# A modulated transformer block: Strassen-Winograd products, windowed attention, Fourier mixing, gated feed-forward

A Trainium2 kernel in Tile, and a series of changes to it. Each change is traced through the code, then its result is given.

The kernel normalises 1024 tokens, transposes them on the PE, modulates them, and forms the input projection as Strassen-Winograd products of fp32r high and low parts. Each pair of 128-column weight blocks has seven products, which accumulate in PSUM banks `X`, `Y` and `Z`; `evac` and `after` drain them into `s` tiles and DRAM scratch. The later modulation rows come in eight groups through `ada_load`, `ada_rows`, `ada_copy` and `ada_done`, woven between the products to fill waits. Later stages do windowed attention with context keys, a Fourier mix, the gated output projection and a convolutional feed-forward part. Eight `ps` banks and forty `s` slots are shared by tag, and each read waits for the writes of its tile; inside `tc.manual_schedule()` each engine takes its work in the order of the code.

## The inputs

The reference program's inputs, by name, type and shape:

~~~text
x: float32 [1, 1024, 1024]
c: float32 [1, 1024]
ctx: float32 [1, 256, 1024]
c_ctx: float32 [1024]
w_mod: float32 [1, 1024, 6144]
b_mod: float32 [1, 6144]
g_pre1: float32 [1, 1024]
g_post1: float32 [1, 1024]
g_pre2: float32 [1, 1024]
g_post2: float32 [1, 1024]
w_in: float32 [1, 1024, 3328]
sink: float32 [1, 8]
w_pa: float32 [1, 512, 1024]
w_pf: float32 [1, 512, 1024]
w_out: float32 [1, 1024, 1024]
w_up: float32 [1, 1024, 5632]
conv_w: float32 [1, 3, 2816]
conv_b: float32 [1, 2816]
w_down: float32 [1, 2816, 1024]
~~~

## The kernel

This version passes the check below. Parts that the changes do not touch are left out, as marked.

~~~python
import math
from contextlib import ExitStack
import numpy as np
import concourse.bass as bass
import concourse.tile as tile
from concourse import mybir
from concourse._compat import with_exitstack
F = mybir.dt.float32
R = mybir.dt.float32r
AF = mybir.ActivationFunctionType
ALU = mybir.AluOpType
AX = mybir.AxisListType
P = 128
D = 1024
S = 1024
L = 256
NT = S // P
KT = D // P
NH, NKV, HD, GRP = 8, 2, 64, 4
FF = 2816
NF = FF // P
EPS = 1e-6
SCALE = HD ** -0.5
Q0, K0, V0, F0, GA0, GF0 = 0, 512, 640, 768, 1280, 2304
NEG = -1e30
VC, VCC, VG1, VG2, VSH1, VSC1, VSH2, VSC2, VCB, VCW = 0, 8, 16, 24, 32, 40, 48, 56, 64, 86
VROWS = VCW + 3 * NF
def fbits(ap):
    return ap.bitcast(F)
@with_exitstack
def block_kernel(ctx: ExitStack, tc: tile.TileContext, t: dict, out: bass.AP, dbg: dict):
    nc = tc.nc
    PSUM = bass.MemoryType.PSUM
    def pool(name, bufs=1, side=None, space=None):
        kw = {}
        if side:
            kw["side"] = side
        if space:
            kw["space"] = space
        return tc.alloc_tile_pool(name=name, bufs=bufs, reuse_waits="tile", **kw) if space != bass.MemoryType.DRAM else tc.alloc_tile_pool(name=name, bufs=bufs, space=space)
# ... lines 41 to 43 left out
    def dscr(name, shape, dtype=F):
        return dram.tile(shape, dtype, tag=name, name=name)
    def s(name, dtype=F):
        return spool.tile([P, 512], dtype, tag="s", name=name, bufs=40)
# ... lines 48 to 50 left out
    def tt(out, a, b, op, eng=None):
        return (eng or nc.vector).tensor_tensor(out=out, in0=a, in1=b, op=op)
    def add(out, a, b, eng=None):
        return tt(out, a, b, ALU.add, eng)
    def sub(out, a, b, eng=None):
        return tt(out, a, b, ALU.subtract, eng)
    def mul(out, a, b, eng=None):
        return tt(out, a, b, ALU.mult, eng)
    def split(hi, lo, src, lo_eng=None):
        copy(hi, src)
        sub(lo, src, fbits(hi), lo_eng)
    def mm3(ps, a, b, start, stop):
        (ah, al), (bh, bl) = a, b
        nc.tensor.matmul(ps, ah, bh, start=start, stop=False, skip_group_check=True)
        nc.tensor.matmul(ps, ah, bl, start=False, stop=False, skip_group_check=True)
        nc.tensor.matmul(ps, al, bh, start=False, stop=stop, skip_group_check=True)
    ident = const.tile([P, P], F, name="ident")
    load(out=ident, in_=t["ident"])
    ones = const.tile([P, P], F, name="ones")
    nc.vector.memset(ones, 1.0)
    vec = const.tile([P, VROWS], F, name="vec")
    sv = const.tile([P, 16], F, name="sv")
    ax = const.tile([P, 2, KT], F, name="ax")
    sx = const.tile([P, 2, KT], F, name="sx")
    a2 = const.tile([P, KT], F, name="a2")
    s2 = const.tile([P, KT], F, name="s2")
# ... lines 77 to 84 left out
    def tiny(name, n, bufs=4, dtype=F):
        return small.tile([P, n], dtype, tag=f"ty{n}", name=name, bufs=bufs)
# ... lines 87 to 104 left out
        def one():
            add(v, parts[:, 0:1], parts[:, 1:2])
            nc.vector.tensor_scalar(out=v, in0=v, scalar1=1.0 / D, scalar2=EPS, op0=ALU.mult, op1=ALU.add)
            nc.scalar.activation(out=sq, in_=v, func=AF.Sqrt)
# ... lines 109 to 122 left out
    MOV = {"P1": "B11", "P2": "B21", "P3": "B22", "P4": "T4n", "P5": "T1", "P6": "T2", "P7": "T3"}
    OPS = ("B11", "B21", "T2", "T1", "T3", "T4n", "B22")
    def hb_tiles(hp, ops, n, ta="ha", tb="hb"):
        res = {}
        for o in ops:
            a = [hp.tile([P, 3, 512], R, tag=ta, name=f"{o}a{i}", bufs=n) for i in range(2)]
            b = [hp.tile([P, 1, 512], R, tag=tb, name=f"{o}b{i}", bufs=n) for i in range(2)]
            res[o] = list(zip(a, b))
        return res
    def hb_puts(hb, o, srcs, eng=None):
        for i, ks in ((0, slice(0, 3)), (1, slice(3, 4))):
            for c, src in srcs.items():
                split(*(x[i][:, :, c * P:(c + 1) * P] for x in hb[o]), src.rearrange("p (k n) -> p k n", k=4)[:, ks, :], eng)
    def hb_part(hb, o, cs, k0, k1, eng=None):
        for c, src in cs.items():
            for i, (a, b) in enumerate(((0, 3), (3, 4))):
# ... lines 139 to 142 left out
    def moving(hb):
        return {o: [[a[:, 0, :], a[:, 1, :], a[:, 2, :], b[:, 0, :]] for a, b in hb[o]] for o in hb}
    START = [(j, p) for p in ("P1", "P2", "P5", "P6", "P7") for j in range(3)] + [(0, "P4"), (0, "P3")]
    STA = {"P1": "A11", "P2": "A12", "P3": "S4", "P4": "A22", "P5": "S1", "P6": "S2", "P7": "S3"}
    BANK = {"P1": "X", "P6": "X", "P7": "X", "P4": "X", "P5": "Y", "P3": "Y", "P2": "Z"}
    FIRST = {"P1", "P5", "P2"}
# ... lines 149 to 156 left out
    def wino(pairs, items, psf, hooks, slots=False, seng=None):
        st = [dict() for _ in pairs]
        seng = seng or nc.gpsimd
        def ready(j):
            return isinstance(pairs[j][0], dict)
# ... lines 162 to 242 left out
        def at_item(k, *fns):
            due.setdefault(k, []).extend(fns)
# ... lines 245 to 252 left out
        def ahead(k):
# ... lines 254 to 269 left out
            for n, fn in ((4, do_lo), (5, do_hi)):
                for i in range(k + 1, min(k + n, m)):
                    if fn is do_lo and ("half", items[i][1]) not in st[items[i][0]] and items[i][1] not in st[items[i][0]]:
                        do_hi(*items[i])
                    fn(*items[i])
        def run2(k0, k1):
            for k in range(k0, k1):
                for h in hooks.get(k, ()):
# ... lines 278 to 294 left out
        def lead(k):
            for ahead, what in ((11, "l"), (5, "a"), (3, "c")):
                if 0 <= k + ahead < m:
                    j, p = items[k + ahead]
                    if what == "c":
                        do_conv(j, p)
                    elif ready(j):
                        if what == "l":
                            do_fetch(j, p)
                    elif j not in seen[what]:
                        seen[what].add(j)
                        if what == "l":
                            do_load(j)
                        else:
                            do_add(j, "S1")
                            do_add(j, "S3")
                            rest(j)
        def main(k):
# ... lines 313 to 315 left out
            after(k)
        def after(k):
            for fn in later.pop(k, ()):
                fn()
            if post.get(k):
                fn = post.pop(k)()
                if fn:
                    later.setdefault(k + 2, []).append(fn)
        def run(k0, k1):
            for k in range(k0, k1):
                for h in hooks.get(k, ()):
# ... lines 327 to 330 left out
            if k1 == m:
                after(m)
        def mm(k, ks=None):
            do_mm(*items[k], ks)
        def evac(k, late=False):
            post[k + 1] = do_evac(*items[k])
            if not late:
                after(k)
        def evac2(k):
            do_evac(*items[k])
        if slots:
            return run2, ahead, flush, due, do_load, do_conv, do_add, mm, evac2, st
        return run, lead, main, do_load, do_conv, do_add, mm, evac, after, st
    psA = pool("psA", 1, space=PSUM)
    def ps(name):
        return psA.tile([P, 512], F, tag="ps", name=name, bufs=8)
    for r0 in range(0, VROWS, P):
        nr = min(P, VROWS - r0)
        vt = s(f"vt{r0}")
        load(out=vt[:nr, :P], in_=t["vecs"][r0:r0 + nr, :])
        pv = ps(f"pv{r0}")
        nc.tensor.transpose(pv[:, :nr], vt[:nr, :P], ident[:nr, :nr])
        copy(vec[:, r0:r0 + nr], pv[:, :nr])
    nc.scalar.activation(out=sv, in_=vec[:, VC:VC + 16], func=AF.Sigmoid)
    nc.scalar.activation(out=small.tile([P, 1], F, name="warm"), in_=sv[:, 0:1], func=AF.Sqrt, scale=0.0)
    mul(sv, sv, vec[:, VC:VC + 16])
    hbp = pool("hb1", 1, side="right")
    hb = hb_tiles(hbp, ("B11", "T1"), 4, "ga", "gb")
    misc = pool("miscW", 1, side="left")
    sv32 = misc.tile([P, KT, 32], F, name="sv32")
    nc.vector.memset(sv32, 0.0)
    nc.vector.tensor_copy(sv32[:, :, 0:2], sv.rearrange("p (c k) -> p k c", c=2))
    sel = misc.tile([P, 2], F, name="sel")
    nc.vector.tensor_reduce(out=sel, in_=ident.rearrange("p (g c) -> p c g", g=4)[:, 0:2, :], op=ALU.add, axis=AX.X)
    x_in = t["x"]
    w_mod = t["w_mod"]
    hraw = {}
    def wm_load(k, c0):
        wm = misc.tile([P, 512], F, tag="wm", name=f"wm{c0}_{k}", bufs=6)
        load(out=wm, in_=w_mod[k * P:(k + 1) * P, c0:c0 + 512])
        return wm
    xs, wms = {}, {}
    junk = misc.tile([P, 512], F, tag="junk", name="junk")
    def x_load(tk):
        xs[tk] = [s(f"x{tk}{i}") for i in range(2)]
        for i in range(2):
            load(out=xs[tk][i], in_=x_in[tk * P:(tk + 1) * P, i * 512:(i + 1) * 512])
    def wm_quarter(a, q, k):
        load(out=a.rearrange("p (w c) -> p w c", w=2),
             in_=w_mod[k * P:(k + 1) * P, :2 * D].rearrange("p (w c) -> p w c", w=2)[:, :, q * 256:(q + 1) * 256])
    def wm_stage(q):
        for k in range(KT):
            i = q % 2 * 8 + k
            if i == 15:
                a = misc.tile([P, 512], F, tag="wm", name=f"wm{q}", bufs=6)
            else:
                if i % 3 == 0:
                    st_.append(hbp.tile([P, 3, 512], F, tag="ha", name=f"ws{q}{i}", bufs=10))
# ... lines 389 to 399 left out
    def x_norm(tk, fill=()):
        fill = list(fill)
        def between():
            if fill:
                fill.pop(0)()
        ss, nm = xss[tk], f"x{tk}"
        v, sq, r, n1 = (tiny(f"{n}{nm}", 2, 8) for n in ("v", "sq", "r", "n1"))
        add(v, ss[:, 0:4:2], ss[:, 1:4:2])
        nc.vector.tensor_scalar(out=v, in0=v, scalar1=1.0 / D, scalar2=EPS, op0=ALU.mult, op1=ALU.add)
        nc.scalar.activation(out=sq, in_=v, func=AF.Sqrt)
        between()
        nc.vector.reciprocal(out=r, in_=sq)
        mul(n1, r, r)
        mul(n1, n1, v)
        between()
        nc.vector.tensor_scalar(out=n1, in0=n1, scalar1=-0.5, scalar2=1.5, op0=ALU.mult, op1=ALU.add)
        mul(r, r, n1)
        for t_ in range(2):
            xr_[tk + t_] = r[:, t_:t_ + 1]
        for f in fill:
            f()
    def x_scale(tk, h, eng):
        if eng is None:
            nc.scalar.activation(out=xs[tk][h], in_=xs[tk][h], func=AF.Identity, scale=xr_[tk])
        else:
            eng.tensor_scalar(out=xs[tk][h], in0=xs[tk][h], scalar1=xr_[tk], scalar2=1.0, op0=ALU.mult, op1=ALU.mult)
    def affine(out, src, kh, eng, ks):
        for k in ks:
            a, b = ax[:, 0, kh * 4 + k:kh * 4 + k + 1], sx[:, 0, kh * 4 + k:kh * 4 + k + 1]
            o, i = out[:, k * P:(k + 1) * P], src[:, k * P:(k + 1) * P]
            if eng is None:
                nc.scalar.activation(out=o, in_=i, func=AF.Identity, scale=a, bias=b)
            else:
                eng.tensor_scalar(out=o, in0=i, scalar1=a, scalar2=b, op0=ALU.mult, op1=ALU.add)
    def x_turn(tk):
        pt[tk] = transpose8(xs[tk], ps, f"x{tk}")
    pt = {}
    def x_raw(tk):
        hraw[tk, 1] = s(f"hr{tk}1")
        copy(hraw[tk, 1], pt[tk][1])
    def x_first(tk, ks=range(4), kh=0, eng=None):
        if ks[0] == 0:
            hraw[tk, kh] = s(f"hr{tk}{kh}")
        affine(hraw[tk, kh], pt[tk][kh], kh, eng, ks)
    def x_second(tk, ks, eng):
        affine(hraw[tk, 1], hraw[tk, 1], 1, eng, ks)
    modp = {}
    sel0 = misc.tile([P, P], F, name="sel0")
    nc.vector.tensor_scalar_mul(sel0, ones, sel[:, 0:1])
    def mod_rows(q, ks):
        if ks[0] == 0:
            modp[q] = ps(f"mr{q}")
        for k in ks:
            g = k % 4 * 32
            nc.tensor.matmul(modp[q][g:g + 32, :], sv32[:, k, :], wms[q, k], start=k < 4, stop=k >= 4, skip_group_check=True)
    def mod_copy(q):
        rows = s(f"mc{q}")
        nc.vector.tensor_copy(rows, modp[q])
        modp[q] = rows
    def mod_turn(q):
        pm = ps(f"pm{q}")
        for i in range(4):
            nc.tensor.matmul(pm[:, 2 * i:2 * i + 2], modp[q][:, i * P:(i + 1) * P], sel, start=True, stop=True)
        modp[q] = pm
    def mod_vec(q):
        k0, ks = 2 * q, slice(2 * q, 2 * q + 2)
        for c in range(2):
            add(sx[:, c, ks], modp[q][:, c:4:2], vec[:, VSH1 + k0:VSH1 + k0 + 2])
            add(ax[:, c, ks], modp[q][:, 4 + c:8:2], vec[:, VSC1 + k0:VSC1 + k0 + 2])
            nc.vector.scalar_tensor_tensor(out=ax[:, c, ks], in0=ax[:, c, ks], scalar=1.0, in1=vec[:, VG1 + k0:VG1 + k0 + 2],
                                           op0=ALU.add, op1=ALU.mult)
    w_in = t["w_in"]
    ropet = [[misc.tile([P, 512], F, tag=f"rope{i}{h}", name=f"rope{i}{h}") for h in range(2)] for i in range(2)]
    def rope_load():
        for i in range(2):
            for h in range(2):
                load(out=ropet[i][h], in_=t["rope"][i, :, h * 512:(h + 1) * 512])
    SWAP = [(i + 16) % 32 for i in range(32)]
# ... lines 478 to 483 left out
    def raw_evac(post, name):
        def ev(q, pst, sn):
# ... lines 486 to 488 left out
            else:
                add(d, pst, sn)
            return lambda: post(q // 10 - 1, q % 10 - 1, d)
        return ev
    def rope_split(src, h, name, dst, r):
        sh = s(f"sh{name}")
        nc.vector.stream_shuffle(sh, src, SWAP)
        mul(sh, sh, ropet[1][h], nc.gpsimd)
        mul(src, src, ropet[0][h])
        add(src, src, sh, nc.gpsimd)
        def done():
            hi, lo = s(f"rh{name}", R), s(f"rl{name}", R)
            split(hi, lo, src)
            for d, part in zip(dst, (hi, lo)):
                store(out=d[r:r + P, h * 512:(h + 1) * 512], in_=fbits(part))
        return done
    def post_kv(m, h, d):
        if m == 0:
            return rope_split(d, h, f"k{h}", (kh_d, kl_d), 0)
        store(out=v_d[:, h * 512:(h + 1) * 512], in_=d)
    def post_q(j):
        def post(m, h, d):
            return rope_split(d, h, f"q{j + m}{h}", (qh_d, ql_d), (j + m) * P)
        return post
    def post_g(j):
        def post(m, h, d):
            nc.scalar.activation(out=d, in_=d, func=AF.Sigmoid)
            store(out=(sga_d, sgf_d)[m][j * P:(j + 1) * P, h * 512:(h + 1) * 512], in_=d)
        return post
    ft = {}
    def post_f(j):
        def post(m, h, d):
            ft[j + m, h] = d
        return post
    mov = moving(hb)
    def w_in_pair(c1, c2, post, nm):
        return (w_quads(w_in, c1, c2), raw_evac(post, nm), nm, mov, 4)
    def g_pair(j):
        return w_in_pair(GA0 + j * P, GF0 + j * P, post_g(j), f"g{j}")
# ... lines 528 to 532 left out
        if j in (2, 4):
            pairs.append(w_in_pair(Q0 + (j - 2) * P, Q0 + (j - 1) * P, post_q(j - 2), f"q{j - 2}"))
    pairs += [w_in_pair(F0 + j * P, F0 + (j + 1) * P, post_f(j), f"f{j}") for j in (0, 2)]
    pairs += [g_pair(j) for j in (6, 7)]
    items = wino_items(len(pairs), START)
    hooks = {}
    def at(k, *fns):
        hooks.setdefault(k, []).extend(fns)
    def gate_rows(i, h):
        def done(rows):
            pg = ps(f"pg{i}{h}")
            nc.tensor.matmul(pg, sel0, rows, start=True, stop=True)
            bt, gp = s(f"bt{i}{h}"), s(f"gp{i}{h}")
            load(out=bt, in_=t["rows"][2 * i:2 * i + 1, h * 512:(h + 1) * 512].to_broadcast([P, 512]))
            load(out=gp, in_=t["rows"][2 * i + 1:2 * i + 2, h * 512:(h + 1) * 512].to_broadcast([P, 512]))
            add(bt, pg, bt)
            mul(bt, bt, gp)
            store(out=gt_d[i, :, h * 512:(h + 1) * 512], in_=bt)
        return done
    def col_vec(w, h):
        def done(rows):
            pc = ps(f"pc{w}{h}")
            for k in range(4):
                nc.tensor.matmul(pc[:, k:k + 1], rows[:, k * P:(k + 1) * P], sel[:, 0:1], start=True, stop=True)
            ks = slice(h * 4, h * 4 + 4)
            if w == 0:
                add(s2[:, ks], pc[:, :4], vec[:, VSH2 + h * 4:VSH2 + h * 4 + 4])
            else:
                add(a2[:, ks], pc[:, :4], vec[:, VSC2 + h * 4:VSC2 + h * 4 + 4])
                nc.vector.scalar_tensor_tensor(out=a2[:, ks], in0=a2[:, ks], scalar=1.0, in1=vec[:, VG2 + h * 4:VG2 + h * 4 + 4],
                                               op0=ALU.add, op1=ALU.mult)
        return done
    groups = [((c0 * 2 + h) * 512, done) for c0, f in ((2, lambda h: gate_rows(0, h)), (3, lambda h: col_vec(0, h)),
                                                       (4, lambda h: col_vec(1, h)), (5, lambda h: gate_rows(1, h)))
              for h, done in ((h, f(h)) for h in range(2))]
    wmt, rowp = {}, {}
    def ada_load(g, ks, spare=True):
        for k in ks:
            if k < 6 and spare:
                if k % 3 == 0:
                    st_.append(hbp.tile([P, 3, 512], F, tag="ha", name=f"wa{g}{k}", bufs=10))
                wmt[g, k] = st_[-1][:, k % 3, :]
                load(out=wmt[g, k], in_=w_mod[k * P:(k + 1) * P, groups[g][0]:groups[g][0] + 512])
            else:
                wmt[g, k] = wm_load(k, groups[g][0])
    def ada_rows(g, half):
        if half == 0:
            rowp[g] = ps(f"ar{g}")
        for k in range(half * 4, half * 4 + 4):
            o = k % 4 * 32
            nc.tensor.matmul(rowp[g][o:o + 32, :], sv32[:, k, :], wmt[g, k], start=k < 4, stop=k >= 4, skip_group_check=True)
    def ada_copy(g):
        rows = s(f"ac{g}")
        copy(rows, rowp[g])
        rowp[g] = rows
    def ada_done(g):
        groups[g][1](rowp[g])
    for g in (6, 7):
        k0 = 20 + (g - 6) * 10
        for k in range(KT):
            at(k0 + k, lambda g=g, k=k: ada_load(g, (k,), False))
        at(k0 + 8, lambda g=g: ada_rows(g, 0))
        at(k0 + 12, lambda g=g: (ada_rows(g, 1), ada_copy(g)))
        at(k0 + 15, lambda g=g: ada_done(g))
    hcr, hc, cxt, wkv = {}, {}, {}, {}
    def ctx_norm(i):
        xt = [s(f"cx{i}{h}") for h in range(2)]
        ss = tiny(f"css{i}", 2, 8)
        for h in range(2):
            load(out=xt[h], in_=t["ctx"][i * P:(i + 1) * P, h * 512:(h + 1) * 512])
            junk = s(f"jc{i}{h}")
            nc.scalar.activation(out=junk, in_=xt[h], func=AF.Square, accum_out=ss[:, h:h + 1])
        r = rstd_of(ss, f"c{i}")
        for h in range(2):
            nc.vector.tensor_scalar_mul(xt[h], xt[h], r)
        cxt[i] = xt
    def ctx_turn(i):
        for kh, pt in enumerate(transpose8(cxt[i], ps, f"c{i}")):
            for k in range(4):
                kk = kh * 4 + k
                if i == 0 and k % 2 == 0:
                    hcr[kk // 2] = s(f"hcr{kk // 2}")
                o = (kk % 2) * L + i * P
# ... lines 616 to 620 left out
    def ctx_split():
        for j in range(4):
            hc[j] = (s(f"hch{j}", R), s(f"hcl{j}", R))
            split(*hc[j], hcr[j])
    fold = {}
    tu = small.tile([P, 12], F, tag="tu", name="tu")
    tu2 = small.tile([P, 8], F, tag="tu2", name="tu2")
    pt_ = small.tile([P, 16], F, tag="pt_", name="pt_")
    def fold_group(g):
# ... lines 630 to 638 left out
        fe, fo = s(f"fe{g}"), s(f"fo{g}")
        add(fe[:, 1:], f0[:, 1:], f1[:, :0:-1], nc.gpsimd)
        sub(fo[:, 1:], f0[:, 1:], f1[:, :0:-1], nc.gpsimd)
        nc.vector.tensor_copy(tu[:, 4 + g:5 + g], fe[:, 256:257])
        nc.vector.tensor_copy(tu[:, 8 + g:9 + g], fo[:, 256:257])
        fold[g] = []
        for w, src in enumerate((fe, fo)):
            d = s(f"fd{g}{w}")
            for e, op in enumerate((add, sub) if w == 0 else (sub, add)):
                op(d[:, e * 256 + 1:e * 256 + 256], src[:, 1:256], src[:, 511:256:-1], nc.gpsimd if w else None)
                if w == 0:
                    op(d[:, e * 256:e * 256 + 1], f0[:, 0:1], f1[:, 0:1])
# ... lines 651 to 653 left out
    NI = len(items)
    where = {it: k for k, it in enumerate(items)}
    NP = len(pairs)
    for g in range(4):
        at(where[NP - 4 + g // 2, "P3"] + 2 + g % 2, lambda g=g: fold_group(g))
    at(NI - 14, lambda: ctx_norm(0))
    at(NI - 13, lambda: ctx_norm(1))
    at(NI - 10, lambda: ctx_turn(0))
    at(NI - 8, lambda: ctx_turn(1))
    at(NI - 6, ctx_split)
    vT, dtr = [], {}
    def late_loads(i):
        if i == 0:
            c128.append(s("c128"))
            load(out=c128[0][:, :2 * P], in_=t["dftc"])
            alt.append(s("alt"))
            load(out=alt[0], in_=t["alt"].to_broadcast([P, 512]))
        elif i == 1:
            for j in range(4):
                wkv[j] = s(f"wkv{j}")
                load(out=wkv[j].rearrange("p (k c) -> p k c", k=2),
                     in_=w_in[j * 256:(j + 1) * 256, K0:K0 + 256].rearrange("(k p) c -> p k c", p=P))
        elif i == 2:
            for j in range(4):
                wr = wkv[j]
                wkv[j] = (s(f"wkvh{j}", R), s(f"wkvl{j}", R))
                split(*wkv[j], wr)
        elif i == 3:
            for h in range(2):
                vT.append(s(f"vT{h}"))
                load(out=vT[h], in_=v_d[:, h * 512:(h + 1) * 512])
        else:
            for j in range(2):
                dtr[0, j] = s(f"dt0{j}")
                load(out=dtr[0, j], in_=t["dft"][0, j * P:(j + 1) * P, :])
    c128, alt = [], []
    for i, k in enumerate((14, 11)):
        at(NI - k, lambda i=i: late_loads(i))
    run, lead, main, pre, conv, sums, mm, evac, after, st = wino(pairs, items, ps, hooks, seng=nc.vector)
    with tc.manual_schedule():
        for tk in range(4):
# ... lines 695 to 737 left out
        mod_vec(0)
        def alt_(i):
            return nc.vector if i % 2 else None
        for c in range(4):
            x_first(c, (0, 1), 0, alt_(c))
        hb_part(hb, "B11", {c: hraw[c, 0] for c in (0, 2, 1, 3)}, 0, 2)
        mod_rows(1, range(8))
        ada_load(0, range(KT))
        conv(0, "P1")
        mm(0, range(2))
        mod_copy(1)
        conv(1, "P1")
        mod_turn(1)
        mod_vec(1)
        for tk in range(4):
            x_first(tk, (2, 3), 0, alt_(tk))
        mm(1, range(2))
        conv(2, "P1")
        hb_part(hb, "B11", {c: hraw[c, 0] for c in (0, 2, 1, 3)}, 2, 4)
        mm(2, range(2))
        mod_rows(2, range(8))
# ... lines 759 to 764 left out
        engs = (nc.vector, None, None, nc.vector)
        b21 = {c: hraw[c, 1] for c in (0, 1, 3, 2)}
        for c in range(4):
            x_second(c, (0, 1), engs[c])
# ... lines 769 to 772 left out
        hb_part(hb, "B21", b21, 0, 2)
        conv(0, "P2")
        mod_copy(3)
        mod_turn(3)
        x_square(4)
        x_square(5)
        mod_vec(3)
        def turn(tk, kh):
            p_ = ps(f"ptx{tk}{kh}")
            for k in range(4):
                nc.tensor.transpose(p_[:, k * P:(k + 1) * P], xs[tk][kh][:, k * P:(k + 1) * P], ident)
            pt.setdefault(tk, {})[kh] = p_
        def t1(c, eng=None):
            sub(hraw[c, 0], hraw[c + 4, 0], hraw[c, 0], eng)
        for c in range(4):
            x_second(c, (2, 3), engs[c])
# ... lines 789 to 791 left out
        for tk in (4, 5):
            x_scale(tk, 0, nc.vector)
        conv(1, "P2")
        x_square(6)
        x_square(7)
        for tk in (4, 5):
            turn(tk, 0)
        conv(2, "P2")
        mm(4)
        x_norm(6)
        for tk in (6, 7):
            x_scale(tk, 0, nc.vector)
        for tk in (4, 5):
            x_first(tk, range(4), 0, alt_(tk))
        ada_rows(0, 0)
        for tk in (6, 7):
            turn(tk, 0)
        for tk in (6, 7):
            x_first(tk, range(4), 0, alt_(tk))
        mm(5)
        ada_rows(0, 1)
        for c in range(4):
            t1(c)
        sums(0, "S1")
        hb_puts(hb, "T1", {c: hraw[c, 0] for c in range(4)})
        conv(0, "P5")
        ada_copy(0)
        ada_load(3, range(KT))
        for tk in range(4, 8):
            x_scale(tk, 1, None)
        ada_rows(1, 0)
        ada_rows(1, 1)
        ada_copy(1)
        ada_load(4, range(KT))
        for tk in (4, 5):
            turn(tk, 1)
        for j in range(3):
            evac(j)
        for j in range(3, 6):
            evac(j, True)
        sums(1, "S1")
        conv(1, "P5")
        for tk in (4, 5):
            x_first(tk, range(4), 1)
        ada_done(0)
        mm(6)
        for tk in (6, 7):
            turn(tk, 1)
        sums(2, "S1")
        conv(2, "P5")
        for tk in (6, 7):
            x_first(tk, range(4), 1)
        mm(7)
        ada_rows(2, 0)
        for j in range(3):
            sums(j, "S3")
            sums(j, "S2")
        conv(0, "P6")
        mm(8)
        ada_rows(2, 1)
        ada_done(1)
        for c in range(4):
            sub(hraw[c, 0], hraw[c + 4, 1], hraw[c, 0])
        hb_puts(hb, "T2", {c: hraw[c, 0] for c in range(4)})
        ada_copy(2)
        ada_load(5, range(KT))
        ada_rows(3, 0)
        ada_rows(3, 1)
        ada_done(2)
        ada_copy(3)
        conv(1, "P6")
        conv(2, "P6")
        mm(9)
        ada_rows(4, 0)
        ada_done(3)
        for j in range(4, 7):
            after(j)
        evac(9)
        for c in range(4):
            sub(hraw[c + 4, 0], hraw[c + 4, 1], hraw[c + 4, 0])
        mm(10)
        ada_rows(4, 1)
        ada_copy(4)
        hb_puts(hb, "T3", {c: hraw[c + 4, 0] for c in range(4)})
        mm(11)
        ada_rows(5, 0)
        ada_done(4)
        for j in range(3):
            conv(j, "P7")
        evac(10)
        evac(11)
        for c in range(4):
            sub(hraw[c, 0], hraw[c, 1], hraw[c, 0])
        for k in range(-12, 12):
            lead(k)
        mm(12)
        ada_rows(5, 1)
        ada_copy(5)
        mm(13)
        mm(14)
        ada_done(5)
        hb_puts(hb, "T4n", {c: hraw[c, 0] for c in range(4)})
        hb_puts(hb, "B22", {c: hraw[c + 4, 1] for c in range(4)})
        for k in range(12, 15):
            lead(k)
            evac(k)
        for k in range(15, 17):
            lead(k)
            mm(k)
            evac(k)
    run(17, NI - 5)
    with tc.manual_schedule():
        lead(NI - 5)
        lead(NI - 4)
        mm(NI - 5)
        evac(NI - 5)
        for i in range(3, 5):
            late_loads(i)
        late_loads(2)
        mm(NI - 4)
        mm(NI - 3)
        evac(NI - 3)
        pkv = [ps(f"pkv{m}") for m in range(2)]
        for j in range(4):
            wh, wl = wkv[j]
            for k in range(2):
                for m in range(2):
                    o = k * 256 + m * P
                    mm3(pkv[m][:, :L], (wh[:, o:o + P], wl[:, o:o + P]), tuple(x[:, k * L:(k + 1) * L] for x in hc[j]),
                        j == 0 and k == 0, j == 3 and k == 1)
        c128, alt = c128[0], alt[0]
        ptu = ps("ptu")
        nc.tensor.matmul(ptu[:, :8], c128[:, :P], tu[:, :8], start=True, stop=True)
        nc.tensor.matmul(ptu[:, 8:12], c128[:, P:2 * P], tu[:, 8:12], start=True, stop=True)
        mm(NI - 2)
        mm(NI - 1)
        misc.release()
        hbp.release()
        mid = pool("mid", 1, side="right")
        miscA = pool("miscA", 1, side="left")
        def m2(name, dtype=F):
            return mid.tile([P, 512], dtype, tag="m", name=name, bufs=28)
        def mp(name, w, dtype=F):
            return mid.tile([P, 640], dtype, tag="p", name=name, bufs=12)[:, :w]
        def m4(name, dtype=F):
            return mid.tile([P, 1024], dtype, tag="l", name=name, bufs=6)
# ... lines 938 to 952 left out
        mask = miscA.tile([P, 1152], F, tag="mask", name="mask")
        load(out=mask, in_=t["mask"])
        snk = miscA.tile([P, NH], F, tag="snk", name="snk")
# ... lines 956 to 961 left out
        tuo = small.tile([P, 12], F, tag="tuo", name="tuo")
# ... lines 963 to 967 left out
        for j in range(2):
            dtr[1, j] = s(f"dt1{j}")
            load(out=dtr[1, j], in_=t["dft"][1, j * P:(j + 1) * P, :])
        nsnk = miscA.tile([P, NH], F, tag="nsnk", name="nsnk")
        nc.vector.tensor_scalar_mul(nsnk, snk, -1.0)
        after(NI - 2)
        evac(NI - 2)
        after(NI - 1)
        evac(NI - 1)
        after(NI)
        psA.release()
    psB = pool("psB", 1, space=PSUM)
    def ps1(name, tag="ps", bufs=2):
        return psB.tile([P, 512], F, tag=tag, name=name, bufs=bufs)
    vst = {}
    def v_stack(i, src):
        pv = ps1(f"pvs{i}", "pt")
        for k in range(2):
            nc.tensor.transpose(pv[:, k * P:(k + 1) * P], src[:, k * P:(k + 1) * P], ident)
        vt = m2(f"vst{i}", R)
        hi = vt.rearrange("p (b x d) -> p b x d", b=4, x=2)
# ... lines 989 to 994 left out
    def dft_chan(g):
        chan[g] = []
        for w in range(2):
            pa_ = ps1(f"pab{g}{w}", "pt")
            for j in range(4):
                nc.tensor.matmul(pa_[:, j * P:(j + 1) * P], fold[g][w][:, j * P:(j + 1) * P], c128[:, w * P:(w + 1) * P], start=True, stop=True)
            hi, lo = s(f"abh{g}{w}", R), s(f"abl{g}{w}", R)
            split(hi, lo, pa_)
            chan[g].append((hi, lo))
    pqs = {}
    def dft_pos(g, wide=False):
        if wide:
            pp = psB.tile([P, 1024], F, tag="ss", name=f"ppq{g}", bufs=2)
# ... lines 1008 to 1015 left out
    def dft_out(g):
# ... lines 1017 to 1028 left out
        for h, o in ((0, o0), (1, o1)):
            four[g, h] = (s(f"fh{g}{h}", R), s(f"fl{g}{h}", R))
            split(*four[g, h], o, None if g == 3 else nc.gpsimd)
    aT = {(kv, h): m4(f"aT{kv}{h}") for kv in range(NKV) for h in range(2)}
    def att_load(b, kv):
        nm = f"{b}{kv}"
        qs = []
        for i, src in enumerate((qh_d, ql_d)):
            q_ = miscA.tile([P, 512], R, tag="q", name=f"qs{nm}{i}", bufs=6)
# ... lines 1038 to 1042 left out
    class Unit:
        def __init__(self, b, kv):
            self.b, self.kv, self.nm = b, kv, f"{b}{kv}"
            self.k0, self.k1 = max(0, b - 1), min(NT, b + 2)
            self.nl = (self.k1 - self.k0) * P
            self.w = self.nl + L
            mo = P if b == 0 else 0
            self.mk = mask[:, 640:640 + self.w] if b == NT - 1 else mask[:, mo:mo + self.w]
            self.tiles = list(range(self.k0, self.k1)) + [8, 9]
            self.qs = att_load(b, kv)
            self.pt, self.parts = {}, {}
        def score(self, g):
# ... lines 1055 to 1057 left out
            ssc = psB.tile([P, 1024], F, tag="ss", name=f"ss{self.nm}{g}", bufs=2)
            for i in range(2):
                nc.tensor.matmul(ssc[:, lo:512], self.qs[i][:, g * P:(g + 1) * P], kst[self.kv][:, self.k0 * P:self.k1 * P], start=i == 0, stop=i == 1)
            for i in range(2):
                nc.tensor.matmul(ssc[:, 512:768], self.qs[i][:, g * P:(g + 1) * P], kc[:, self.kv * L:(self.kv + 1) * L], start=i == 0, stop=i == 1)
            p_ = mp(f"p{self.nm}{g}", self.w)
            nc.vector.tensor_tensor_reduce(out=p_, in0=ssc[:, lo:768], in1=self.mk, op0=ALU.add, op1=ALU.max, scale=1.0,
# ... lines 1065 to 1076 left out
        def norm(self):
            add(self.sm, self.sm, self.es)
            nc.vector.reciprocal(out=self.sm, in_=self.sm)
            for g in range(GRP):
                nc.gpsimd.tensor_scalar(out=self.pt[g], in0=self.pt[g], scalar1=self.sm[:, g:g + 1], scalar2=1.0, op0=ALU.mult, op1=ALU.mult)
        def turn(self, j):
            pp = ps1(f"pp{self.nm}{j}", "pt")
            for g in range(GRP):
                nc.tensor.transpose(pp[:, g * P:(g + 1) * P], self.pt[g][:, j * P:(j + 1) * P], ident)
            self.parts[j] = (m2(f"ph{self.nm}{j}", R), m2(f"pl{self.nm}{j}", R))
            split(*self.parts[j], pp)
        def prod(self, j):
# ... lines 1089 to 1093 left out
            for i in range(2):
                nc.tensor.matmul(self.po, v_, self.parts[j][i], start=j == 0 and i == 0, stop=j == n - 1 and i == 1, skip_group_check=True)
        def fold(self):
            tp = m2(f"tp{self.nm}")
# ... lines 1098 to 1104 left out
    def merge_raw(w, j, nm):
        raw = s(f"w{nm}{j}")
        load(out=raw.rearrange("p (k c) -> p k c", k=4), in_=w[:, j * P:(j + 1) * P].rearrange("(k p) c -> p k c", p=P))
        return raw
    def merge_w(w, j, nm, eng=nc.gpsimd, raw=None):
        if raw is None:
            raw = merge_raw(w, j, nm)
# ... lines 1112 to 1122 left out
    def pf_weights(j):
        if j < KT:
            pfw[j] = merge_w(t["w_pf"], j, "pf", raw=pfw[j])
# ... lines 1126 to 1167 left out
    EARLY = 2
    PA = ((0, 0), (1, 0), (0, 1), (1, 1)) + tuple((j, h) for j in range(2, KT) for h in range(2))
    pal, msp = {}, {}
    def pa_load(j, h, alloc):
        pal[j, h] = (alloc(f"sga{j}{h}"), alloc(f"mf{j}{h}"))
        for x, src in zip(pal[j, h], (sga_d, mf_d)):
            load(out=x, in_=src[j * P:(j + 1) * P, h * 512:(h + 1) * 512])
# ... lines 1175 to 1186 left out
    U = [(b, kv) for b in range(NT) for kv in range(NKV)]
    NU = len(U)
    def unit(i):
        if 0 <= i < NU and isinstance(U[i], tuple):
            U[i] = Unit(*U[i])
        return U[i] if 0 <= i < NU else None
    def v_stacks(*js):
        for i in js:
            v_stack(i, vT[i // 2][:, (i % 2) * 256:(i % 2) * 256 + 256] if i < 4 else vcT)
# ... lines 1196 to 1257 left out
    for i in range(EARLY):
        pa_tile(*PA[i], psB.tile([P, 1024], F, tag="ss", name=f"pa{i}", bufs=2)[:, :512])
# ... lines 1260 to 1267 left out
    def ps(name):
        return psC.tile([P, 512], F, tag="ps", name=name, bufs=8)
    hbl = pool("hbl", 1, side="left")
    miscO = pool("miscO", 1, side="left")
    G1 = [miscO.tile([P, 512], F, tag=f"G1{h}", name=f"G1{h}") for h in range(2)]
    def so(name):
        return miscO.tile([P, 512], F, tag="so", name=name, bufs=9)
    ow = pool("ow", 1, side="right")
    def o2(name, tag, n):
        return ow.tile([P, 512], R, tag=tag, name=name, bufs=n)
    wo, w0s = {}, []
    def wo_load(k, h):
        raw = s(f"wor{k}{h}")
        load(out=raw, in_=t["w_out"][k * P:(k + 1) * P, h * 512:(h + 1) * 512])
        if h == 0:
            if k == 0:
                w0 = [hbl.tile([P, 3, 512], R, tag="ha", name=f"w0a{i}", bufs=4)[:, j, :] for i in range(4) for j in range(3)]
                w0s.extend(w0 + [hbl.tile([P, 1, 512], R, tag="hb", name=f"w0b{i}", bufs=4)[:, 0, :] for i in range(4)])
# ... lines 1286 to 1296 left out
    ssy = small.tile([P, NT + 1, 4], F, tag="ssy", name="ssy")
# ... lines 1298 to 1306 left out
    def y_square(tk, h):
        nc.scalar.activation(out=so(f"jy{tk}{h}"), in_=yp[tk], func=AF.Square, accum_out=ssy[:, tk, h:h + 1])
    def xr_load(tk):
        xr[tk] = [so(f"xr{tk}{i}") for i in range(2)]
        for i in range(2):
            load(out=xr[tk][i], in_=x_in[tk * P:(tk + 1) * P, i * 512:(i + 1) * 512])
    def x1_store(tk):
        for h in range(2):
            store(out=x1_d[tk * P:(tk + 1) * P, h * 512:(h + 1) * 512], in_=xr[tk][h])
    def y_norm(tk, n, fill=()):
        fill = list(fill)
        def between():
            if fill:
                fill.pop(0)()
# ... lines 1321 to 1335 left out
    def y_gate(tk, h):
        z = s(f"z{tk}{h}")
        zn[tk, h] = z
        nc.vector.scalar_tensor_tensor(out=z, in0=(y0[tk], yp[tk])[h], scalar=ry[tk, 0], in1=G1[h], op0=ALU.mult, op1=ALU.mult)
    def y_res(tk, h, eng):
        add(xr[tk][h], xr[tk][h], zn[tk, h], eng)
    def x_sq(tk, h):
        nc.scalar.activation(out=zn[tk, h], in_=xr[tk][h], func=AF.Square, accum_out=ssy[:, tk + 1, 2 + h:3 + h])
    def z_scale(tk, h, eng):
        eng.tensor_scalar(out=zn[tk, h], in0=xr[tk][h], scalar1=ry[tk, 1], scalar2=1.0, op0=ALU.mult, op1=ALU.mult)
    def y_turn(tk):
        pt[tk] = transpose8([zn[tk, h] for h in range(2)], ps, f"z{tk}")
        for kh in range(2):
            h2[tk, kh] = s(f"h2{tk}{kh}")
# ... lines 1350 to 1365 left out
    HF = NF // 2
    CH = [(0, HF % 3)] + [(c, 3) for c in range(HF % 3, HF, 3)]
    place = {c0 + k: (c, k) for c, (c0, nk) in enumerate(CH) for k in range(nk)}
    def split_early(c, p):
        return p in ("P1", "P2", "P4") or c == 0
# ... lines 1371 to 1373 left out
    def g_store(f, p, *parts):
        c, k = place[f % HF]
        for d, x in zip(g_d[c, p], parts):
            store(out=d[:, :, k * P:(k + 1) * P].rearrange("m p t -> p m t"), in_=x.rearrange("p (m t) -> p m t", t=P))
    def g_ready(f, p, src):
        hi, lo = s(f"gh{p}{f}", R), s(f"gl{p}{f}", R)
        copy(hi, src)
        return [(1, lambda: sub(lo, src, fbits(hi)) and None), (3, lambda: g_store(f, p, fbits(hi), fbits(lo)))]
# ... lines 1382 to 1385 left out
        def step(p, op, d, a, b):
            return lambda: (op(d, a, b, nc.gpsimd), [(2, lambda: g_ready(f, p, d)) if early else (2, lambda: g_store(f, p, d))])[1]
        return [(0, step("P5", add, s1, a21, a22)), (0, step("P7", sub, a21, a11, a21)),
                (1, step("P6", sub, a11, s1, a11)), (3, step("P3", sub, a12, a12, a11))]
    def up_pair(i, f):
        gt = {}
        def finish():
            u = ubuf[i % 2]
            cw = [vec[:, VCW + w * NF + f:VCW + w * NF + f + 1] for w in range(3)]
            tb = miscF[0].tile([P, S], F, tag="tb", name=f"tb{f}", bufs=2)
            def scale():
                nc.scalar.activation(out=tb, in_=u[:, 1:1025], func=AF.Identity, scale=cw[1], bias=vec[:, VCB + f:VCB + f + 1])
            def conv():
                nc.vector.scalar_tensor_tensor(out=tb, in0=u[:, 0:1024], scalar=cw[0], in1=tb, op0=ALU.mult, op1=ALU.add)
                nc.vector.scalar_tensor_tensor(out=tb, in0=u[:, 2:1026], scalar=cw[2], in1=tb, op0=ALU.mult, op1=ALU.add)
            def silu():
                nc.scalar.activation(out=tb, in_=tb, func=AF.Silu)
# ... lines 1403 to 1437 left out
    def d_place(c, o):
        slot = (c * 7 + OPS.index(o)) % 9
        parts = []
        for i in range(2):
            if slot < 7:
                hp, n = (hbl, 4) if slot < 2 else (hbp, 10)
                a = hp.tile([P, 3, 512], R, tag="ha", name=f"d{o}{c}{i}", bufs=n)
                parts.append([a[:, k, :] for k in range(3)])
            else:
                hp, n = (hbl, 4) if slot == 7 and i == 0 else (hbp, 10)
                parts.append([hp.tile([P, 1, 512], R, tag="hb", name=f"d{o}{c}{i}{k}", bufs=n)[:, 0, :] for k in range(3)])
# ... lines 1449 to 1452 left out
        def ld(n, kh, h):
            raw[n] = d_load(c, kh, h)
# ... lines 1455 to 1458 left out
        def put_low(o, n, k):
            sub(dmov[c][o][1][k], raw[n][k], fbits(dmov[c][o][0][k]))
# ... lines 1461 to 1464 left out
        def split_at(i, o, n, k):
            at(i, lambda: put(o, n, k))
            at(i + 1, lambda: put_low(o, n, k))
# ... lines 1468 to 1486 left out
    ssd = small.tile([P, NT, 2], F, tag="ssd", name="ssd")
    x1t = {}
    def y_tile(i, n):
        if len(yd) < 3:
            return s(f"yd{i}{n}")
        return miscD[0].tile([P, 512], F, tag="yd", name=f"yd{i}{n}", bufs=13)
    def d_square(i, n):
        nc.scalar.activation(out=s(f"jd{i}{n}"), in_=yd[i, n], func=AF.Square, accum_out=ssd[:, i, n:n + 1])
    def d_gate(i, n):
        mul(yd[i, n], yd[i, n], G2[n], nc.gpsimd)
    def d_out(i, n, r, y=None):
        nc.vector.scalar_tensor_tensor(out=yd[i, n], in0=yd[i, n] if y is None else y, scalar=r, in1=x1t[i, n], op0=ALU.mult, op1=ALU.add)
    def d_store(i, n):
        store(out=out[i * P:(i + 1) * P, n * 512:(n + 1) * 512], in_=yd[i, n])
    def x1_load(i):
        for h in range(2):
            x1t[i, h] = s(f"xf{i}{h}")
            load(out=x1t[i, h], in_=x1_d[i * P:(i + 1) * P, h * 512:(h + 1) * 512])
# ... lines 1505 to 1544 left out
    START = [(j, p) for p, n in (("P1", 3), ("P2", 2), ("P5", 3), ("P6", 3), ("P7", 3)) for j in range(n)] + [(0, "P4"), (0, "P3"), (1, "P4")]
# ... lines 1546 to 1556 left out
    def swap_misc():
        miscF[0].release()
        miscD.append(pool("miscD", 1, side="left"))
    def load_g2():
        for h in range(2):
            G2.append(s(f"G2{h}"))
            load(out=G2[h], in_=gt_d[1, :, h * 512:(h + 1) * 512])
# ... lines 1564 to 1566 left out
    with tc.manual_schedule():
# ... lines 1568 to 1609 left out
        def t1(c, eng=None):
            sub(h2[c, 0], h2[c + 4, 0], h2[c, 0], eng)
        def t2(c, eng=None):
            sub(h2[c, 0], h2[c + 4, 1], h2[c, 0], eng)
# ... lines 1614 to 1649 left out
        for i in range(2):
            u = miscF[0].tile([P, S + 2], F, tag=f"u{i}", name=f"u{i}")
# ... lines 1652 to 1696 left out
        M = len(items)
# ... lines 1698 to 1778 left out
def kernel(**inputs):
# ... lines 1780 to 1783 left out
    t = {k: nc.dram_tensor(f"in_{k}", v.shape, mybir.dt.from_np(v.dtype), kind="ExternalInput").ap() for k, v in a.items()}
    o = nc.dram_tensor("out_0", (S, D), F, kind="ExternalOutput").ap()
# ... lines 1786 to 1790 left out
~~~

## The check

Each version is built for the chip and then run in the instruction-level simulator with its race detector on. The run must end, and the outputs must be finite and agree with the reference within bounds. A version can fail by a data race (a PSUM bank conflict among them), a semaphore race, a deadlock, NaN or inf, wrong values, a read of memory that it has not written, or a refusal by the build. The simulator fills memory that was never written with NaN and refuses most reads of bytes that still belong to an earlier tile. Tile gives a tile its slot at its first write; tiles of one tag take their slots in the order in which the code first writes them, while other ready work may be reordered; a deadlock over slots is found when the kernel is built.

## Change 1, to the kernel above

~~~diff
--- before.py
+++ after.py
@@ -806,10 +806,10 @@
         ada_rows(0, 0)
         for tk in (6, 7):
             turn(tk, 0)
-        for tk in (6, 7):
-            x_first(tk, range(4), 0, alt_(tk))
         mm(5)
         ada_rows(0, 1)
+        for tk in range(4, 8):
+            x_first(tk, range(4), 0, alt_(tk // 2 + 1))
         for c in range(4):
             t1(c)
         sums(0, "S1")
~~~

The change moves `x_first` for row blocks 6 and 7 to after `mm(5)` and `ada_rows(0, 1)`, in a loop that also covers blocks 4 and 5, whose earlier `x_first` call stays. Two things are to be checked: whether the eight `ps` slots suffice with `ptx40` and `ptx50` held until the new loop, and whether `t1` reads complete values from the rebound `hraw[4, 0]` and `hraw[5, 0]`.

`BANK` gives `P1` bank `X` and `P2` bank `Z`, so after `mm(4)` five `ps` slots hold products. `ptx40`, `ptx50` and `ar0` make eight, and `ptx60` would be the ninth. The second reads of `ptx40` and `ptx50` run on VectorE, since `alt_(tk // 2 + 1)` is `alt_(3)` for both. They need those two tiles, `ax`, `sx` and the next two `s` tiles, and nothing that the PE has yet to write. The Trainium skill's Big Picture page gives each engine its own instruction stream, so they run while the PE waits, and both slots come free for `ptx60` and `ptx70`. ScalarE's `x_first` of blocks 6 and 7 frees those in turn for pair 2's `Z` bank in `mm(5)`. Eight are held, and no wait closes a circle.

`range(4)` starts at 0, so the loop binds new `hr` tiles and writes four pieces of 128 columns, all 512, from the unchanged `pt[tk][0]`. `t1` follows the loop and waits for these writes. The earlier two tiles have no reader. `t1` reads complete values, the same up to rounding.

Verdict: it passes the check.

Result: the version passed the check.

## Change 2, to the kernel above

~~~diff
--- before.py
+++ after.py
@@ -513,7 +513,7 @@
     def post_g(j):
         def post(m, h, d):
             nc.scalar.activation(out=d, in_=d, func=AF.Sigmoid)
-            store(out=(sga_d, sgf_d)[m][j * P:(j + 1) * P, h * 512:(h + 1) * 512], in_=d)
+            return lambda: store(out=(sga_d, sgf_d)[m][j * P:(j + 1) * P, h * 512:(h + 1) * 512], in_=d) and None
         return post
     ft = {}
     def post_f(j):
@@ -539,16 +539,21 @@
     def at(k, *fns):
         hooks.setdefault(k, []).extend(fns)
     def gate_rows(i, h):
-        def done(rows):
-            pg = ps(f"pg{i}{h}")
-            nc.tensor.matmul(pg, sel0, rows, start=True, stop=True)
+        def fetch():
             bt, gp = s(f"bt{i}{h}"), s(f"gp{i}{h}")
             load(out=bt, in_=t["rows"][2 * i:2 * i + 1, h * 512:(h + 1) * 512].to_broadcast([P, 512]))
             load(out=gp, in_=t["rows"][2 * i + 1:2 * i + 2, h * 512:(h + 1) * 512].to_broadcast([P, 512]))
+            gtr[i, h] = bt, gp
+        def done(rows):
+            bt, gp = gtr[i, h]
+            pg = ps(f"pg{i}{h}")
+            nc.tensor.matmul(pg, sel0, rows, start=True, stop=True)
             add(bt, pg, bt)
             mul(bt, bt, gp)
-            store(out=gt_d[i, :, h * 512:(h + 1) * 512], in_=bt)
-        return done
+        def keep():
+            store(out=gt_d[i, :, h * 512:(h + 1) * 512], in_=gtr[i, h][0])
+        return fetch, done, keep
+    gtr = {}
     def col_vec(w, h):
         def done(rows):
             pc = ps(f"pc{w}{h}")
@@ -561,7 +566,7 @@
                 add(a2[:, ks], pc[:, :4], vec[:, VSC2 + h * 4:VSC2 + h * 4 + 4])
                 nc.vector.scalar_tensor_tensor(out=a2[:, ks], in0=a2[:, ks], scalar=1.0, in1=vec[:, VG2 + h * 4:VG2 + h * 4 + 4],
                                                op0=ALU.add, op1=ALU.mult)
-        return done
+        return None, done, None
     groups = [((c0 * 2 + h) * 512, done) for c0, f in ((2, lambda h: gate_rows(0, h)), (3, lambda h: col_vec(0, h)),
                                                        (4, lambda h: col_vec(1, h)), (5, lambda h: gate_rows(1, h)))
               for h, done in ((h, f(h)) for h in range(2))]
@@ -585,15 +590,21 @@
         rows = s(f"ac{g}")
         copy(rows, rowp[g])
         rowp[g] = rows
-    def ada_done(g):
-        groups[g][1](rowp[g])
+    def ada_done(k, g):
+        fetch, done, keep = groups[g][1]
+        if fetch:
+            at(k, fetch)
+            at(k + 6, keep)
+        at(k + 3, lambda: done(rowp[g]))
+    for g in range(6):
+        ada_done(17 + 2 * g, g)
     for g in (6, 7):
-        k0 = 20 + (g - 6) * 10
+        k0 = 28 + (g - 6) * 10
         for k in range(KT):
             at(k0 + k, lambda g=g, k=k: ada_load(g, (k,), False))
         at(k0 + 8, lambda g=g: ada_rows(g, 0))
         at(k0 + 12, lambda g=g: (ada_rows(g, 1), ada_copy(g)))
-        at(k0 + 15, lambda g=g: ada_done(g))
+        ada_done(k0 + 13, g)
     hcr, hc, cxt, wkv = {}, {}, {}, {}
     def ctx_norm(i):
         xt = [s(f"cx{i}{h}") for h in range(2)]
@@ -833,7 +844,6 @@
         conv(1, "P5")
         for tk in (4, 5):
             x_first(tk, range(4), 1)
-        ada_done(0)
         mm(6)
         for tk in (6, 7):
             turn(tk, 1)
@@ -849,7 +859,6 @@
         conv(0, "P6")
         mm(8)
         ada_rows(2, 1)
-        ada_done(1)
         for c in range(4):
             sub(hraw[c, 0], hraw[c + 4, 1], hraw[c, 0])
         hb_puts(hb, "T2", {c: hraw[c, 0] for c in range(4)})
@@ -857,27 +866,24 @@
         ada_load(5, range(KT))
         ada_rows(3, 0)
         ada_rows(3, 1)
-        ada_done(2)
-        ada_copy(3)
         conv(1, "P6")
         conv(2, "P6")
+        ada_copy(3)
         mm(9)
         ada_rows(4, 0)
-        ada_done(3)
-        for j in range(4, 7):
+        for j in range(4, 9):
             after(j)
         evac(9)
         for c in range(4):
             sub(hraw[c + 4, 0], hraw[c + 4, 1], hraw[c + 4, 0])
         mm(10)
         ada_rows(4, 1)
-        ada_copy(4)
         hb_puts(hb, "T3", {c: hraw[c + 4, 0] for c in range(4)})
         mm(11)
         ada_rows(5, 0)
-        ada_done(4)
         for j in range(3):
             conv(j, "P7")
+        ada_copy(4)
         evac(10)
         evac(11)
         for c in range(4):
@@ -886,12 +892,11 @@
             lead(k)
         mm(12)
         ada_rows(5, 1)
-        ada_copy(5)
+        hb_puts(hb, "T4n", {c: hraw[c, 0] for c in range(4)})
         mm(13)
         mm(14)
-        ada_done(5)
-        hb_puts(hb, "T4n", {c: hraw[c, 0] for c in range(4)})
         hb_puts(hb, "B22", {c: hraw[c + 4, 1] for c in range(4)})
+        ada_copy(5)
         for k in range(12, 15):
             lead(k)
             evac(k)
~~~

The change makes `post_g` return its store for later execution, splits `gate_rows` into `fetch`, `done` and `keep` run from hooks, and moves several `ada_copy` and `hb_puts` calls. Two things are to be checked: whether every store returned by `post_g` is run by some `after(k)` call before `psA` is released, and whether the forty `s` slots suffice while `ac0` to `ac5` wait for their hooks.

`evac(k)` puts its callback in `post[k + 1]`. `after(k + 1)` calls it, and a function that it returns goes to `later` at `k + 3`. `post_g` now returns its store, so the Sigmoid runs in one `after` and the store needs another, two further on. The last pair is `g_pair(7)`. `evac(NI - 2)` fills `post[NI - 1]`, and `after(NI - 1)` puts the store in `later[NI + 1]`. `evac(NI - 1)` leads through `after(NI)` to `later[NI + 2]`. `after(NI)` is the last call before `psA.release()`, so neither list is ever popped.

`wino_items` closes the last pair with `"P4"` and then `"P3"`. `P4`, with stationary `A22`, completes `X`: the block with `m` 1 and `h` 0, which is rows 896 to 1023, columns 0 to 511 of `sgf_d`. `P3` likewise leaves a block of `sga_d`. No other line writes them.

`ac0` to `ac5` take six of forty `s` slots until hooks 20 to 30, which decides nothing. An unwritten block of `sgf_d` keeps its NaN fill and is read as a gate.

Verdict: it produces NaN or inf.

Result: the version produced NaN or inf.

~~~text
NonfiniteError: sgf_d_79 has 65536 nan elements, 100%
~~~

## Change 3, to the kernel above

~~~diff
--- before.py
+++ after.py
@@ -444,8 +444,6 @@
     def x_second(tk, ks, eng):
         affine(hraw[tk, 1], hraw[tk, 1], 1, eng, ks)
     modp = {}
-    sel0 = misc.tile([P, P], F, name="sel0")
-    nc.vector.tensor_scalar_mul(sel0, ones, sel[:, 0:1])
     def mod_rows(q, ks):
         if ks[0] == 0:
             modp[q] = ps(f"mr{q}")
@@ -539,14 +537,14 @@
     def at(k, *fns):
         hooks.setdefault(k, []).extend(fns)
     def gate_rows(i, h):
-        def done(rows):
+        def done(acc):
             pg = ps(f"pg{i}{h}")
-            nc.tensor.matmul(pg, sel0, rows, start=True, stop=True)
+            nc.tensor.matmul(pg, ones, acc, start=True, stop=True)
             bt, gp = s(f"bt{i}{h}"), s(f"gp{i}{h}")
             load(out=bt, in_=t["rows"][2 * i:2 * i + 1, h * 512:(h + 1) * 512].to_broadcast([P, 512]))
             load(out=gp, in_=t["rows"][2 * i + 1:2 * i + 2, h * 512:(h + 1) * 512].to_broadcast([P, 512]))
             add(bt, pg, bt)
-            mul(bt, bt, gp)
+            mul(bt, bt, gp, nc.gpsimd)
             store(out=gt_d[i, :, h * 512:(h + 1) * 512], in_=bt)
         return done
     def col_vec(w, h):
~~~

The change drops `sel0`, multiplies the accumulated rows by `ones` in `gate_rows`, and puts the product of `bt` and `gp` on the Pool engine. Two things are to be checked: whether summing `acc` over all 128 partitions gives `pg` exactly the `c = 0` gate row, and whether the Pool `mul` has SBUF operands only and is ordered between the `add` into `bt` and its store.

`sv32` is zero except columns 0 and 1 of each group of 32, where `nc.vector.tensor_copy(sv32[:, :, 0:2], ...)` puts the two conditioning vectors, `c = 0` and `c = 1`. `ada_rows` writes `rowp[g][o:o + 32, :]` with `o` 0, 32, 64 and 96. Partitions 0, 32, 64 and 96 therefore hold the `c = 0` sums, partitions 1, 33, 65 and 97 the `c = 1` sums, and the other 120 hold zero. `sel[:, 0:1]` is one on the first four only, and `sel0` spread that column over 128 outputs.

A matmul computes `lhsT.T @ rhs`, so `ones` adds all 128 partitions: four for `c = 0` and four for `c = 1`. `pg` becomes the wanted row plus the `c = 1` row.

The Pool `mul` takes `bt` and `gp`, both `s` tiles in SBUF; `pg` in PSUM is read only by VectorE's `add`. The three steps share `bt`, which orders `add`, `mul` and store. That place holds. All four stored gate halves carry the extra row, and `y_gate` and `d_gate` multiply by them, so the output is wrong.

Verdict: it gives wrong values.

Result: the version gave wrong values.

~~~text
output 0 (1, 1024, 1024): relative error 9.178e-01 (under 2e-2 is asked for); farthest at (0, 348, 128): 19.975557327270508 for 3.2945594787597656
~~~

## Change 4, on top of change 1

~~~diff
--- before.py
+++ after.py
@@ -801,8 +801,6 @@
         x_norm(6)
         for tk in (6, 7):
             x_scale(tk, 0, nc.vector)
-        for tk in (4, 5):
-            x_first(tk, range(4), 0, alt_(tk))
         ada_rows(0, 0)
         for tk in (6, 7):
             turn(tk, 0)
@@ -820,11 +818,18 @@
         for tk in range(4, 8):
             x_scale(tk, 1, None)
         ada_rows(1, 0)
+        for tk in (4, 5):
+            turn(tk, 1)
         ada_rows(1, 1)
+        ada_done(0)
+        for tk in (6, 7):
+            turn(tk, 1)
+        mm(6)
+        for j in range(1, 3):
+            sums(j, "S1")
+            conv(j, "P5")
         ada_copy(1)
         ada_load(4, range(KT))
-        for tk in (4, 5):
-            turn(tk, 1)
         for j in range(3):
             evac(j)
         for j in range(3, 6):
~~~

The change drops the first `x_first` of blocks 4 and 5, moves their second-half `turn` earlier, and inserts `ada_done(0)`, the other turns, `mm(6)`, `sums` and `conv` before `ada_copy(1)`, keeping the later calls. Two things are to be checked: whether the eight `ps` slots suffice up to `evac(0)`, and whether pair 0's `Y` bank holds `P5` exactly once after both `mm(6)` calls.

By `mm(5)` the `X` and `Z` banks of three pairs hold six `ps` slots. The `x_first` loop frees `ptx40` to `ptx70`, and `ada_copy(0)` frees `ar0`. `ada_rows(1, 0)` then writes `ar1`, the seventh, and `turn(4, 1)` writes `ptx41`, the eighth. The second tile of `turn(tk, 1)`, `ptx51`, is a ninth, and the PE, in code order under `tc.manual_schedule()`, stops there.

No holder can leave. `ar1` needs `ada_rows(1, 1)`, PE work behind `ptx51`, and then `ada_copy(1)`. `ptx41` is read by `x_first(tk, range(4), 1)`, whose `s` tile follows `ac1`, the output of that same copy. The `X` banks still await `P6`, `P7` and `P4` on the PE. The `Z` banks await `evac(3)` to `evac(5)`, whose `add(d, pst, sn)` on VectorE stands behind the inserted `ada_done(0)`; its `add(bt, pg, bt)` needs `pg00`, a `ps` tile first written after `ptx51`. The circle is closed.

`Y` is opened by `P5`, which `FIRST` lists. Whether two `mm(6)` calls keep it single is never reached, since the build ends at the slot.

Verdict: it deadlocks.

Result: the version deadlocked.

~~~text
DeadlockException: Deadlock detected!
Tile ptx51_799 (needed by I-800, InstMatmult from kernel.py::783) is waiting for a slot of tag 'ps' of pool 'psA' (bufs=8); all of that tag's slots are held by X_g0_415, X_g1_447, X_g2_474, Z_g0_616, Z_g1_666, Z_g2_708, ar1_789, ptx41_794.
If the tiles on a line above must be live at the same time, raise bufs= for their tag or give some of them another tag.
  line 1791, in kernel: with tile.TileContext(nc, schedule_with_timeline_sim=True) as tc:
~~~

## Change 5, to the kernel above

~~~diff
--- before.py
+++ after.py
@@ -833,7 +833,6 @@
         conv(1, "P5")
         for tk in (4, 5):
             x_first(tk, range(4), 1)
-        ada_done(0)
         mm(6)
         for tk in (6, 7):
             turn(tk, 1)
~~~

The change deletes the `ada_done(0)` call that stood between `x_first` of blocks 4 and 5 and `mm(6)`. Two things are to be checked: whether `gt_d[0, :, 0:512]` is still written before `G1[0]` is filled from it, and whether the `s` slot of `ac0`, written by `ada_copy(0)`, is released in time for the tiles that follow.

`groups` lists two halves for each of four entries, so group 0 is `gate_rows(0, 0)`. Its `done` holds `store(out=gt_d[i, :, h * 512:(h + 1) * 512], in_=bt)` with `i` and `h` both 0, and `done` is reached only through `ada_done(0)`. The calls that remain are `ada_done(1)` to `ada_done(5)` in the manual schedule and groups 6 and 7 at hooks 35 and 45. Group 1 writes columns 512 to 1023 of gate 0, groups 2 to 5 write `s2` and `a2`, and groups 6 and 7 write gate 1. Nothing writes the 128 by 512 block `gt_d[0, :, 0:512]`.

`ada_copy(0)` still reads `ar0` and writes `ac0`. That copy is now the only access to `ac0`, so its `s` slot is released when the copy is done, and `bt00` and `gp00` are never taken. No later `s` tile is kept waiting by it.

`G1[0]` is then filled from memory that the kernel has not written. It reads NaN, and `y_gate` would multiply the first half of every row by it.

Verdict: it produces NaN or inf.

Result: the version produced NaN or inf.

~~~text
NonfiniteError: gt_d_82 has 65536 nan elements, 100%
~~~

## Change 6, to the kernel above

~~~diff
--- before.py
+++ after.py
@@ -820,11 +820,18 @@
         for tk in range(4, 8):
             x_scale(tk, 1, None)
         ada_rows(1, 0)
+        for tk in (4, 5):
+            turn(tk, 1)
         ada_rows(1, 1)
+        ada_done(0)
+        for tk in (6, 7):
+            turn(tk, 1)
+        mm(6)
+        for j in range(1, 3):
+            sums(j, "S1")
+            conv(j, "P5")
         ada_copy(1)
         ada_load(4, range(KT))
-        for tk in (4, 5):
-            turn(tk, 1)
         for j in range(3):
             evac(j)
         for j in range(3, 6):
~~~

The change moves the second-half `turn` of blocks 4 and 5 earlier and inserts `ada_done(0)`, the turns of blocks 6 and 7, `mm(6)`, `sums` and `conv` before `ada_copy(1)`, keeping the later calls. Two things are to be checked: whether pair 0's `Y` bank holds `P5` exactly once after both `mm(6)` calls, and whether the eight `ps` slots suffice from `ada_rows(1, 0)` to `evac(0)`.

`items[6]` is pair 0's `P5`, with stationary `S1`, moving `T1` and bank `Y`; `FIRST` lists `P5` as a product that opens its bank. Both `mm(6)` calls name this same product. Whether `Y` keeps it once is a question of values, and the build ends before any are formed.

When `ada_rows(1, 0)` begins, the `X` and `Z` banks of three pairs hold six `ps` slots. `ar1` is the seventh and `ptx41`, from the moved `turn`, the eighth. `ptx51` needs a ninth, and the PE keeps code order under `tc.manual_schedule()`. `ar1` is released by `ada_copy(1)`, which needs `ada_rows(1, 1)`, now behind `ptx51`. `ptx41` is released by `x_first(tk, range(4), 1)`, whose `s` tile follows `ac1`, written by that copy. `X` awaits later PE products. `Z` awaits `evac(3)` to `evac(5)`, whose VectorE `add(d, pst, sn)` follows the inserted `add(bt, pg, bt)`, and its `pg00` comes after `ptx51` in the tag.

Eight slots are held, and each release leads back to the PE. `pg00`, `ptx61`, `ptx71` and `Y` ask for further slots before `evac(0)`, but `ptx51` is first in line, so the schedule deadlocks there.

Verdict: it deadlocks.

Result: the version deadlocked.

~~~text
DeadlockException: Deadlock detected!
Tile ptx51_799 (needed by I-800, InstMatmult from kernel.py::783) is waiting for a slot of tag 'ps' of pool 'psA' (bufs=8); all of that tag's slots are held by X_g0_415, X_g1_447, X_g2_474, Z_g0_616, Z_g1_666, Z_g2_728, ar1_789, ptx41_794.
If the tiles on a line above must be live at the same time, raise bufs= for their tag or give some of them another tag.
  line 1793, in kernel: with tile.TileContext(nc, schedule_with_timeline_sim=True) as tc:
~~~
